# A change to a kernel

A Trainium2 kernel in raw Bass. Each change is traced through the code before it is run; then its result is given, and at the end why.

## The inputs

From the reference program:

~~~python
D_MODEL = 2048
BATCH = 1
SEQ = 256
DEPTH = 1
DEC_BATCH = 8
DEC_SEQ = 4
PAST_LEN = 256
PAGE_SIZE = 128
HEAD_DIM = 128
N_HEADS = D_MODEL // HEAD_DIM
H_A = N_HEADS // 2
H_M = N_HEADS - H_A
W_A = H_A * HEAD_DIM
W_M = H_M * HEAD_DIM
MIX_WIDTH = W_A + W_M
QK_M = 2 * W_M
N_IN = 3 * W_A + H_A + QK_M + 2 * W_M + 2 * H_M
D_FF = 128 * ((8 * D_MODEL // 3 + 127) // 128)
CONV_W = 4
MLSTM_CHUNK = 64
Q_BLOCK = 128
EPS = 1e-6
ATTN_SCALE = HEAD_DIM ** -0.5
kernel_name = 'fox_mlstm_parallel_heads_macaron_step'
~~~

The reference program's inputs, by name, type and shape:

~~~text
x_prompt: float32 [1, 256, 2048]
x_sample: float32 [8, 4, 2048]
cache_k: float32 [1, 20, 128, 8, 128]
cache_v: float32 [1, 20, 128, 8, 128]
cache_logf: float32 [1, 20, 128, 8]
state_conv: float32 [1, 8, 3, 2048]
state_C: float32 [1, 8, 8, 128, 128]
state_n: float32 [1, 8, 8, 128]
state_m: float32 [1, 8, 8]
page_table: int32 [8, 2]
g_ffn1: float32 [1, 2048]
w1_gate: float32 [1, 2048, 5504]
w1_up: float32 [1, 2048, 5504]
w1_down: float32 [1, 5504, 2048]
g_mix: float32 [1, 2048]
w_in: float32 [1, 2048, 7192]
b_fox_f: float32 [1, 8]
b_m_i: float32 [1, 8]
b_m_f: float32 [1, 8]
conv_w: float32 [1, 4, 2048]
conv_b: float32 [1, 2048]
g_q: float32 [1, 128]
g_k: float32 [1, 128]
g_out_a: float32 [1, 8, 128]
g_out_m: float32 [1, 8, 128]
w_out: float32 [1, 2048, 2048]
g_ffn2: float32 [1, 2048]
w2_gate: float32 [1, 2048, 5504]
w2_up: float32 [1, 2048, 5504]
w2_down: float32 [1, 5504, 2048]
~~~

## The kernel

This version passes the check below. Parts that the changes do not touch are left out, as marked.

~~~python
from contextlib import ExitStack
import concourse.bass as bass
from concourse import mybir
from concourse.alu_op_type import AluOpType as ALU
F32 = mybir.dt.float32
F32R = mybir.dt.float32r
I32 = mybir.dt.int32
ACT = mybir.ActivationFunctionType
AX = mybir.AxisListType
P = 128
D = 2048
KD = D // P
TP = 256
NB = 8
TS = 4
SM = NB * TS
T = TP + SM
H = 8
HD = 128
NPG = 2
# ... lines 21 to 30 left out
UW = 1024
SLOTS = 4
NBANK = 8
# ... lines 34 to 36 left out
TT = [(0, P), (1, P), (2, SM)]
class Group:
    def __init__(self, turn, index, nk, real, tiles):
        self.turn, self.index, self.real, self.tiles = turn, index, real, tiles
        self.turns = nk // SLOTS
        self.width = P * len(tiles)
def plan():
    turn, index, out = 0, 0, {}
# ... lines 45 to 51 left out
        for name, count, nk, real, tiles in part:
# ... lines 53 to 56 left out
def build(nc, A, O):
# ... lines 58 to 60 left out
    def sem(name):
        if name not in sems:
            sems[name] = ctx.enter_context(nc.semaphore(name))
        return sems[name]
    def area(side):
        scope = ExitStack()
        return scope, lambda name, shape, dt=F32: scope.enter_context(nc.sbuf_tensor(name, shape, dt, side=side))
# ... lines 68 to 75 left out
    ident, ones = t_("ident", [P, P]), t_("ones", [P, P])
    upper = t_("upper", [P, P])
    neg_upper, neg_ones = t_("neg_upper", [P, P]), t_("neg_ones", [P, P])
# ... lines 79 to 87 left out
    vecs = t_("vecs", [P, 146])
    gq_scaled = t_("gq_scaled", [P, 1])
    w_gates = t_("w_gates", [P, KD, 3 * H])
    b_gates = t_("b_gates", [P, 3 * H])
    G = t_("G", [P, 3, 3 * H])
    LF = t_("LF", [P, 3, 2 * H])
    pages_sb = t_("pages_sb", [1, NB * NPG], I32)
# ... lines 95 to 98 left out
    xt = t_("xt", [P, 2, T])
    root, root_r = sq[0:H, :, :], sq_r[0:H, :, :]
    rs, rs_r = twin("left", t_, "rs", [P, 2, T])
    rsx = t_("rsx", [P, T])
    x_sq, x_acc = (sq[:, 0, :], sq[:, 1, :]), xt[:, 1, :]
    sq_ring = [sq[:, 0, :], sq[:, 1, :], xt[:, 0, :], xt[:, 1, :]]
    root_parts = rs_r[0:H, :, :], root_r
    gates_row = rs[0:3 * H, 0, :]
    ps = ctx.enter_context(nc.psum_tensor("ps", [P, NBANK, 512], F32))
    V_FFN, V_MIX, V_CB, V_CW, V_GQ, V_GK, V_GA, V_GM = (0, 32), 16, 48, 64, 128, 129, 130, 138
# ... lines 109 to 117 left out
    xm_hi, xm_lo = operand_memory("xm")
# ... lines 119 to 136 left out
    with scope_mixer:
        ya = m_("ya", [P, H, T])
        scope, l_ = area("left")
        with scope:
            qa, ka = l_("qa", [P, H, T]), l_("ka", [P, H, T])
            kn, vn = l_("kn", [P, 3, H * HD]), l_("vn", [P, 3, H * HD])
            mx, nmx, den, rden = (l_(n, [P, 2, 2]) for n in ("mx", "nmx", "den", "rden"))
            neg_c, neg_c_r = twin("left", l_, "neg_c", [H, TP])
            neg_c_parts = rs_r[0:H, 1, 0:TP], neg_c_r[:, :]
            page = l_("page", [P, 3, H * HD])
# ... lines 147 to 151 left out
            with scope_p:
                lt = p_("lt", [P, 3, 3, 2 * H])
                w_gates_hi, w_gates_lo = (p_(n, [P, KD, 3 * H], F32R) for n in ("w_gates_hi", "w_gates_lo"))
# ... lines 155 to 194 left out
    bank_done, banks_free = sem("bank_done"), sem("banks_free")
    small_loaded, pool_const = sem("small_loaded"), sem("pool_const")
    out_stored = sem("out_stored")
    G_A, G_M, G_O = groups["in_a"].index, groups["in_m"].index, groups["out"].index
    def wait_bank(eng, g, turn, gi, b):
        n = len(g.tiles)
        if b < n - 1:
            eng.wait_ge(bank_done, gi * (NBANK - 1) + (b + 1 if b < n - 2 else NBANK - 1))
# ... lines 203 to 205 left out
    def x_final(eng, i, t):
        if i == 0 and t < KD - 1:
            eng.wait_ge(sem("xT_copied"), t + 1)
        elif i == 0:
            eng.wait_ge(banks_free, NBANK)
        else:
            g = groups["down0b" if i == 1 else "out"]
            eng.wait_ge(banks_free, NBANK + g.index * NBANK + t + 1)
# ... lines 214 to 216 left out
    wi, wo = tiles_of(A["w_in"]), tiles_of(A["w_out"])
    @block.sync
    def _(sp):
        def load_turn(turn, slots, parts, fresh=False):
            for s in slots:
                if not fresh:
                    sp.wait_ge(w_hi_ready, turn * SLOTS + (s + 1 - SLOTS))
                    sp.wait_ge(w_lo_ready, turn * SLOTS + (s + 1 - SLOTS))
                for c, src in parts(s):
                    sp.dma_start(w_raw[:, s, c:c + src.shape[-1]], src).then_inc(w_loaded[s], 32 // len(parts(s)))
        def load_group(g, turn, unit_src, start=0):
            whole = g.real // SLOTS
            with sp.Fori(start, whole) as kt:
                load_turn(turn + kt, range(SLOTS), lambda s: unit_src(kt * SLOTS + s))
            if whole < g.turns:
                load_turn(turn + whole, range(SLOTS), lambda s: unit_src(min(whole * SLOTS + s, g.real - 1)))
        def load_swiglu(n):
# ... lines 234 to 245 left out
            with sp.Fori(0, 2) as i:
                load_group(g, i * g.turns + g.turn, down(0, i * UW))
            g = groups[f"gu{n}b"]
            with sp.Fori(0, 5) as i:
                load_group(g, i * g.turns + g.turn, gate_up(i * 512 + CHUNK * P, 512))
            g = groups[f"down{n}b"]
            with sp.Fori(0, 2) as i:
                load_group(g, i * g.turns + g.turn, down(CHUNK, i * UW))
        for half in range(2):
            c = slice(half * D // 2, (half + 1) * D // 2)
            sp.dma_start(x_rows[:, 1, c], A["x_prompt"][0, P:2 * P, c]).then_inc(sem(f"x_loaded{half}"), 16)
# ... lines 257 to 264 stand in the diff
                meanwhile()
# ... lines 266 to 281 stand in the diff
                    sp.wait_ge(out_stored, 6 * 16)
                if 3 <= p < 6:
                    sp.wait_ge(sem("kpT_done"), 2 * (NB * NPG - 5 + p))
                if p == 6:
                    sp.wait_ge(sem("sT_done"), NB * NPG + 1)
                if p >= VRING:
                    sp.wait_ge(sem("sample_pv"), p - VRING + 1)
                load_page(A["cache_v"], p, v_page[p % VRING], sem(f"v_loaded{p % VRING}"))
        def state_traffic():
            sp.wait_ge(banks_free, NBANK + G_O * NBANK)
            def load_state(h):
                sp.dma_start(C[:, h % 2, :, :], A["state_C"][0, :, h, :, :].rearrange("b d e -> d b e")).then_inc(
# ... lines 294 to 296 left out
            for h in range(H):
                sp.wait_ge(sem("C_new"), 2 * (h + 1))
                sp.dma_start(O["C_sample"][0, :, h, :, :].rearrange("b d e -> d b e"), C[:, h % 2, :, :]).then_inc(
                    sem(f"C_stored{h % 2}"), 16)
                if h + 2 < H:
                    sp.wait_ge(sem(f"C_stored{h % 2}"), 16 * (h // 2 + 1))
# ... lines 303 to 309 stand in the diff
        load_turn(n_turns, range(2), lambda s: [(0, wd[1][s, :, 0:UW])])
        for s in range(2):
            sp.wait_ge(w_loaded[s], 32 * (n_turns + 1))
    SUM_QK, SUM_Y = 0, 16
    @block.gpsimd
    def _(pool):
        nc.gpsimd.memset(ones[:, :], 1.0).then_inc(pool_const, 1)
        nc.gpsimd.memset(ident[:, :], 0.0).then_inc(pool_const, 1)
# ... lines 318 to 332 left out
        def small(dst, src):
            pool.dma_start(dst, src).then_inc(small_loaded, 16)
# ... lines 335 to 346 left out
        for c, name in enumerate(("b_fox_f", "b_m_f", "b_m_i")):
            small(b_gates[:, c * H:(c + 1) * H], A[name].to_broadcast([P, H]))
        small(pages_sb[:, :], A["page_table"].rearrange("b n -> (b n)").unsqueeze(0))
        def store(dst, src):
            pool.dma_start(dst, src).then_inc(out_stored, 16)
        pool.wait_ge(small_loaded, 16 * 16)
        pool.wait_ge(banks_free, NBANK + G_A * NBANK)
        for p in range(NB * NPG):
            pid = pool.value_load(pages_sb[0:1, p:p + 1], min_val=0, max_val=A["cache_logf"].shape[1] - 1)
            pool.dma_start(lf_past[:, p, :], A["cache_logf"][0][bass.ds(pid, 1), :, :]
                           .rearrange("a s h -> (a s) h")).then_inc(sem("lf_past_loaded"), 16)
# ... lines 358 to 369 stand in the diff
        pool.dma_start(n_rows[:, 0, :], A["state_n"][0].rearrange("b h d -> (b h) d")).then_inc(sem("state_loaded"), 16)
        pool.dma_start(m0[:, :], A["state_m"][0].rearrange("b h -> h b")).then_inc(sem("state_loaded"), 16)
        for j in range(H, 2 * H):
            pool.wait_ge(sem("conv_used"), 2 * (j + 1))
            nc.gpsimd.tensor_scalar(ext[:, j, 0:T], ext[:, j, 0:T], SCALE, None, ALU.mult).then_inc(sem("km_ready"), 1)
        pool.wait_ge(sem("kmn_ready"), 6)
        pool.wait_ge(sem("nat_ready"), 1)
        for t, n in TT:
            k3 = kmn[0:n, t, :].rearrange("p (h d) -> p h d", h=H)
            nc.gpsimd.tensor_tensor(k3, k3, nat[0:n, 3 + t, :].unsqueeze(2).to_broadcast([n, H, HD]),
# ... lines 380 to 414 left out
        for kind in ("C_stored", "Cp_stored"):
            for b in range(2):
                pool.wait_ge(sem(f"{kind}{b}"), 16 * (H // 2))
# ... lines 418 to 422 left out
    def _(act):
        def split_hi(turn, slot, width):
# ... lines 425 to 427 left out
            nc.scalar.copy(w_hi[:, slot, 0:width], w_raw[:, slot, 0:width]).then_inc(w_hi_ready, 1)
        def split_turns(g, turn, n, after):
            with act.Fori(1, n) as kt:
                for s in range(SLOTS):
                    split_hi(turn + kt, s, g.width)
            split_pair(turn + n, 0, after)
        def split_pair(turn, s, width):
            split_hi(turn, s, width)
            split_hi(turn, s + 1, width)
        def split_groups(g, n, after, last=False):
# ... lines 438 to 442 left out
                act.wait_ge(sem("sum_done"), i - 3)
# ... lines 444 to 447 left out
        def x_hi(i, t):
            x_final(act, i, t)
            gain = (V_FFN[0], V_MIX, V_FFN[1])[i] + t
            nc.scalar.activation(X_OP[i][0][:, t, :], X[:, t, :], ACT.Copy,
                                 scale=vecs[:, gain:gain + 1]).then_inc(sem("xn_hi"), 1)
# ... lines 453 to 459 left out
        def sqrt(i, out, src):
            act.wait_ge(sem("mean_ready"), i + 1)
            nc.scalar.activation(out, src, ACT.Sqrt).then_inc(sem("sqrt_ready"), 1)
# ... lines 463 to 482 left out
        def last_half(i, g, after):
            turn0 = g.turn + g.turns
# ... lines 485 to 493 left out
        def swiglu(n):
            gate = mem[n]["gate"]
            for part in "cab":
# ... lines 497 to 508 left out
                with act.Fori(0, NGRP[part]) as i:
                    turn0 = i * g.turns + g.turn
# ... lines 511 to 521 left out
        act.dma_start(g1_rows[:, :], A["g_ffn1"].rearrange("l (r p) -> (l r) p", p=P)).then_inc(sem("g1_loaded"), 16)
        for half in range(2):
            c = slice(half * D // 2, (half + 1) * D // 2)
            act.dma_start(x_rows[:, 0, c], A["x_prompt"][0, 0:P, c]).then_inc(sem(f"x_loaded{half}"), 16)
            act.dma_start(x_rows[0:SM, 2, c], A["x_sample"].rearrange("b t d -> (b t) d")[:, c]).then_inc(
                sem(f"x_loaded{half}"), 16)
        g = groups["gu0c"]
        act.wait_ge(sem("g1_ready"), 1)
        for pair in range(2):
            x_hi(0, 2 * pair)
            x_hi(0, 2 * pair + 1)
            split_pair(0, 2 * pair, g.width)
        swiglu(0)
        g = groups["in_a"]
# ... lines 536 to 557 stand in the diff
            for q, c0, c1 in ((0, 0, P), (1, P, 384)):
                nc.scalar.activation(Sm[:, b, c0:c1], Sm[:, b, c0:c1], ACT.Exp, bias=nmx[:, b, q:q + 1],
                                     accum_out=den[:, b, q:q + 1]).then_inc(sem("p_exp"), 1)
        def pt_copy(h):
            act.wait_ge(sem("pt_done"), h + 1)
            if h >= 2:
                act.wait_ge(sem("o_done"), h - 1)
            nc.scalar.copy(PT[:, h % 2, :], ps[:, 2 + h % 2, 0:384]).then_inc(sem("pt_ready"), 1)
        def keys_copy(p):
            act.wait_ge(sem("kpT_done"), 2 * p + 1)
            if p >= 2:
                act.wait_ge(sem("sT_done"), p - 1)
            nc.scalar.copy(kpT[:, p % 2, 0:512], ps[:, 5, :]).then_inc(sem("kpT_lo"), 1)
# ... lines 571 to 581 left out
        nc.scalar.copy(PTs[:, :], ps[:, 0, :]).then_inc(sem("sample_pT_ready"), 1)
# ... lines 583 to 585 left out
        nc.scalar.activation(em_row[:, :], m_row[:, :], ACT.Exp, scale=-1.0).then_inc(sem("rows_exp"), 1)
        nc.scalar.activation(ws_row[:, 0:TP], r_row[:, 0:TP], ACT.Exp, bias=nR_row[:, TP - 1:TP]).then_inc(sem("rows_exp"), 1)
        nc.scalar.activation(ws_row[:, TP:T], ws_row[:, TP:T], ACT.Exp).then_inc(sem("rows_exp"), 1)
        nc.scalar.activation(s_rows[:, 0, :], s_rows[:, 0, :], ACT.Exp).then_inc(sem("rows_exp"), 1)
# ... lines 590 to 604 left out
        act.wait_ge(banks_free, NBANK + G_O * NBANK)
        for i in range(6):
            t, half, n = i // 2, i % 2, TT[i // 2][1]
            act.wait_ge(sem("kmT_done"), i + 1)
            nc.scalar.copy(kmn[0:n, t, half * 512:half * 512 + 512], ps[0:n, i, :]).then_inc(sem("kmn_ready"), 1)
# ... lines 610 to 614 left out
        nc.scalar.activation(Ws[:, :, :], Ws[:, :, :], ACT.Exp).then_inc(sem("ws_exp"), 1)
        for h in range(H):
# ... lines 617 to 625 left out
            nc.scalar.copy(em_all[:, h % 2, :], ps[:, 6, 0:TP]).then_inc(sem("em_ready"), 1)
# ... lines 627 to 629 left out
            nc.scalar.copy(Cp[:, h % 2, :], ps[:, 7, 0:HD]).then_inc(sem("Cp_ready"), 1)
# ... lines 631 to 633 left out
            nc.scalar.copy(n_rows[0:SM, h % 2, :], ps[0:SM, 7, TP + NB:TP + NB + HD]).then_inc(sem("qC_rows"), 1)
# ... lines 635 to 645 left out
        for i in range(12):
            if i % 2 == 0:
                act.wait_ge(sem("y_rows_done"), i + 1)
                t, n = TT[i // 4]
                nc.scalar.copy(y_rows[0:n, t, (i % 4) * 512:(i % 4 + 1) * 512], ps[0:n, i % 4, :]).then_inc(sem("y_rows_ready"), 1)
    @block.vector
    def _(dve):
        chain = [0]
        def link(ins):
            chain[0] += 1
            ins.then_inc(sem("dve_chain"), 1)
            dve.wait_ge(sem("dve_chain"), chain[0])
# ... lines 658 to 661 left out
        def split_turns(g, turn, n, after):
            with dve.Fori(1, n) as kt:
                for s in range(SLOTS):
                    split_lo(turn + kt, s, g.width)
            split_pair(turn + n, 0, after)
        def split_pair(turn, s, width):
            split_lo(turn, s, width)
            split_lo(turn, s + 1, width)
        def rsqrt_mean(i, y, v, tmp, src, width):
            nc.vector.tensor_scalar(v, src, 1.0 / width, EPS, ALU.mult, ALU.add).then_inc(sem("mean_ready"), 1)
            dve.wait_ge(sem("sqrt_ready"), i + 1)
            link(nc.vector.reciprocal(y, y))
            link(nc.vector.tensor_tensor(tmp, y, y, ALU.mult))
            link(nc.vector.scalar_tensor_tensor(tmp, v, -0.5, tmp, ALU.mult, ALU.mult))
# ... lines 676 to 682 stand in the diff
            return nc.vector.tensor_tensor(lo, x, hi.bitcast(F32), ALU.subtract)
        def operand_lo(t, dst_hi, dst_lo):
            dve.wait_ge(sem("xn_hi"), 32 + t + 1)
            nc.vector.tensor_tensor(dst_lo[:, t, :], xt[:, t % 2, :], dst_hi[:, t, :].bitcast(F32),
                                    ALU.subtract).then_inc(sem("xn_ready"), 1)
        def x_lo(i, t):
            dve.wait_ge(sem("xn_hi"), (0, 16, 48)[i] + t + 1)
            gain = (V_FFN[0], V_MIX, V_FFN[1])[i] + t
            hi, lo = X_OP[i]
            nc.vector.scalar_tensor_tensor(lo[:, t, :], X[:, t, :], vecs[:, gain:gain + 1], hi[:, t, :].bitcast(F32),
                                           ALU.mult, ALU.subtract).then_inc(sem("xn_ready"), 1)
        def x_add(i, t):
            dve.wait_ge(sem("x_squared"), KD * i + t + 1)
            if t >= 2:
                dve.wait_ge(sem("x_added"), (KD - 1) * i + t - 1)
            if t >= 1:
                nc.vector.tensor_tensor(x_acc, x_acc, x_sq[t % 2], ALU.add).then_inc(sem("x_added"), 1)
        def first_group(i, g):
# ... lines 701 to 717 left out
            if i == 0:
                dve.wait_ge(sem("vecT_done"), 1)
                link(nc.vector.tensor_copy(vecs[:, KD:146], ps[:, 6, KD:146]))
                nc.vector.tensor_scalar(gq_scaled[:, :], vecs[:, V_GQ:V_GQ + 1], SCALE, None, ALU.mult).then_inc(
# ... lines 722 to 724 left out
        def last_half(i, g, scale, after):
            turn0 = g.turn + g.turns
# ... lines 727 to 740 left out
        def swiglu(n):
            hid_hi, hid_lo = mem[n]["hid"]
            gate, up = mem[n]["gate"], mem[n]["up"]
            for part in "cab":
                g = groups[f"gu{n}{part}"]
                t0, f0, nj = TILE0[f"gu{n}{part}"], HID0[part], len(g.tiles) // 2
                def scaled(i, turn0):
                    for j in range(nj):
                        wait_bank(dve, g, turn0, i + g.index, 2 * j)
                        nc.vector.tensor_tensor(gate[:, j, :], ps[:, 2 * j, 0:T], rsx[:, :], ALU.mult).then_inc(
                            sem("gate_scaled"), 1)
                        wait_bank(dve, g, turn0, i + g.index, 2 * j + 1)
# ... lines 753 to 778 left out
                with dve.Fori(0, NGRP[part]) as i:
                    turn0 = i * g.turns + g.turn
# ... lines 781 to 797 left out
        def residual(g, half, scale):
            for b in range(NBANK):
                wait_bank(dve, g, half * g.turns + g.turn, half + g.index, b)
                x = X[:, half * NBANK + b, :]
                nc.vector.scalar_tensor_tensor(x, ps[:, b, 0:T], scale, x, ALU.mult, ALU.add).then_inc(banks_free, 1)
# ... lines 803 to 826 left out
        nc.vector.tensor_copy(vecs[:, 0:KD], ps[:, 0, 0:KD]).then_inc(sem("g1_ready"), 1)
        dve.wait_ge(sem("g1_ready"), 1)
        for t in range(KD):
# ... lines 830 to 833 left out
            else:
                ins.then_inc(banks_free, NBANK)
        x_lo(0, 0)
        x_lo(0, 1)
        split_pair(0, 0, g.width)
        x_lo(0, 2)
        x_lo(0, 3)
        split_pair(0, 2, g.width)
        swiglu(0)
        first_group(1, groups["in_a"])
        link(nc.vector.tensor_copy(w_gates_hi[:, :, :], w_gates[:, :, :]))
        nc.vector.tensor_tensor(w_gates_lo[:, :, :], w_gates[:, :, :], w_gates_hi[:, :, :].bitcast(F32),
# ... lines 846 to 890 stand in the diff
            b = h % 2
            if h >= 2:
                dve.wait_ge(sem("pt_done"), h - 1)
            for q, c0, c1 in ((0, 0, P), (1, P, 384)):
                link(nc.vector.tensor_tensor(Sm[:, b, c0:c1], ps[:, b, c0:c1], mask_q[:, c0:c1], ALU.add))
                link(nc.vector.tensor_reduce(mx[:, b, q:q + 1], Sm[:, b, c0:c1], AX.X, ALU.max))
            nc.vector.tensor_scalar(nmx[:, b, :], mx[:, b, :], -1.0, None, ALU.mult).then_inc(sem("s_masked"), 1)
# ... lines 898 to 907 left out
        def keys_copy(p):
            dve.wait_ge(sem("kpT_done"), 2 * p + 2)
# ... lines 910 to 912 left out
        def queries_apart(b):
            if b >= 2:
                dve.wait_ge(sem("sT_done"), NPG * (b - 1))
            nc.vector.tensor_tensor(
                qz[:, b % 2, :].rearrange("p (h g q) -> p h g q", h=H, g=H),
                qa[:, :, TP + b * TS:TP + (b + 1) * TS].unsqueeze(1).to_broadcast([P, H, H, TS]),
                one_hot[:, :, :].unsqueeze(3).to_broadcast([P, H, H, TS]), ALU.mult).then_inc(sem("qz_ready"), 1)
        dve.wait_ge(sem("qk_normed"), 2 * H)
# ... lines 921 to 935 left out
        dve.wait_ge(sem("lf_past_loaded"), 16 * NB * NPG)
        dve.wait_ge(sem("sT_done"), NB * NPG)
        for c in range(NPG):
            last = nc.vector.tensor_scalar(
# ... lines 940 to 942 left out
        last.then_inc(sem("nl_ready"), 1)
        dve.wait_ge(sem("sT_done"), NB * NPG + 1)
# ... lines 945 to 967 left out
        for half in range(2):
# ... lines 969 to 992 left out
        ins = nc.vector.tensor_copy(s_rows[:, 2, :], em_row[:, TP:T])
# ... lines 994 to 1046 left out
        for i in range(6):
            t, half, n = i // 2, i % 2, TT[i // 2][1]
# ... lines 1049 to 1069 left out
        def queries_by_sequence(h):
# ... lines 1071 to 1074 left out
            nc.vector.tensor_tensor(
                qw_apart[h % 2][:, :, :].rearrange("p b (g t) -> p b g t", g=NB),
                qw[:, h, :].rearrange("p (g t) -> p g t", g=NB).unsqueeze(1).to_broadcast([P, NB, NB, TS]),
                one_hot[:, :, :].unsqueeze(3).to_broadcast([P, NB, NB, TS]), ALU.mult).then_inc(sem("qw_apart"), 1)
        queries_by_sequence(0)
        for h in range(H):
            b = h % 2
            dve.wait_ge(sem("sm_done"), h + 1)
            nc.vector.tensor_tensor(Wt[:, b, :], ps[:, 1, 0:384], mask_t[:, :], ALU.add).then_inc(sem("e_logits"), 1)
# ... lines 1084 to 1089 left out
            for c in range(2):
                x = C[:, b, 4 * c:4 * c + 4, :]
                nc.vector.tensor_tensor(x, x, ps[:, 3 + c, :].rearrange("p (b e) -> p b e", b=4), ALU.add).then_inc(sem("C_new"), 1)
# ... lines 1093 to 1096 left out
            nc.vector.tensor_tensor(n_new[:, 1:1 + NB, h], n_new[:, 1:1 + NB, h], ps[:, 7, 256:256 + NB],
                                    ALU.add).then_inc(sem("n_new_ready"), 1)
# ... lines 1099 to 1114 left out
        for kind in ("C_stored", "Cp_stored"):
            for b in range(2):
                dve.wait_ge(sem(f"{kind}{b}"), 16 * (H // 2))
        dve.wait_ge(sem("sum_done"), SUM_Y + 2 * H)
        link(rsqrt_mean(3, root, rs[0:H, :, :], xt[0:H, :, :], ps[0:H, 1:3, 0:T], HD))
        parts(root, *root_parts).then_inc(sem("root_ready"), 1)
        for j in range(KD + 1):
            if j < KD:
# ... lines 1123 to 1125 left out
                gain = vecs[:, (V_GA if j < H else V_GM) + j % H:(V_GA if j < H else V_GM) + j % H + 1]
# ... lines 1127 to 1133 left out
        last_half(2, groups["out"], 1.0, groups["gu1c"].width)
        dve.wait_ge(out_stored, 12 * 16)
        swiglu(1)
        for i in range(12):
            if i % 2 == 1:
                dve.wait_ge(sem("y_rows_done"), i + 1)
                t, n = TT[i // 4]
                nc.vector.tensor_copy(y_rows[0:n, t, (i % 4) * 512:(i % 4 + 1) * 512], ps[0:n, i % 4, :]).then_inc(sem("y_rows_ready_v"), 1)
# ... lines 1142 to 1148 stand in the diff
                pe.wait_ge(x_ready[0], kt * SLOTS + (x_ready[1] + slots[-1] + 1))
                for b, c in enumerate(g.tiles):
                    if first and pair == 0:
                        pe.wait_ge(banks_free, gi * NBANK + (b + 1))
                    out = ps[:, b, 0:T]
                    for s in slots:
                        hi, lo, k = w_hi[:, s, c:c + P], w_lo[:, s, c:c + P], kt * SLOTS + s
                        mm(out, hi, x_hi[:, k, :], start=first and pair == 0 and s == slots[0], stop=False)
                        mm(out, hi, x_lo[:, k, :], start=False, stop=False)
                        ins = mm(out, lo, x_hi[:, k, :], start=False, stop=last and pair == 1 and s == slots[-1])
                    if b == len(g.tiles) - 1:
# ... lines 1160 to 1165 stand in the diff
            with pe.Fori(1, g.turns - 1) as kt:
                turn_products(g, turn0, gi, kt, x_hi, x_lo, False, False, x_ready)
            turn_products(g, turn0, gi, g.turns - 1, x_hi, x_lo, False, True, x_ready)
        def first_group(i, g, x_hi, x_lo, x_ready):
            turn_products(g, g.turn, g.index, 0, x_hi, x_lo, True, False, x_ready)
            with pe.Fori(1, g.turns - 1) as kt:
                turn_products(g, g.turn, g.index, kt, x_hi, x_lo, False, False, x_ready)
            if i == 0:
                pe.wait_ge(small_loaded, 16 * 16)
                tr(ps[:, 6, 0:P], vec_rows[:, 0, :], ident[:, :])
                tr(ps[:, 6, P:P + 18], vec_rows[0:18, 1, :], ident[0:18, 0:18]).then_inc(sem("vecT_done"), 1)
            pe.wait_ge(banks_free, NBANK + g.index * NBANK)
            pe.wait_ge(sem("x_added"), (KD - 1) * (i + 1))
# ... lines 1179 to 1186 left out
        def sums(i, bank, stop_start):
            pe.wait_ge(sem("sq_ready"), i + 1)
            mm(ps[:, bank, 0:T], ones[:, :], sq_ring[i % 4], start=stop_start[0],
               stop=stop_start[1]).then_inc(sem("sum_done"), 1)
        def spread_row(out, h, parts, start=True):
            mm(out, sel[:, h, :], parts[0], start=start, stop=False)
            return mm(out, sel[:, h, :], parts[1], start=False, stop=True)
        def head_sums(i0, bank, heads):
            for j in heads:
                pe.wait_ge(sem("sq_ready"), i0 + j + 1)
                mm(ps[0:H, bank + j // H, 0:T], one_hot[:, j % H, :], sq_ring[(i0 + j) % 4], start=j % H == 0,
                   stop=j % H == H - 1).then_inc(sem("sum_done"), 1)
        def head_spread(bank, used, used0, n):
            pe.wait_ge(sem("root_ready"), n + 1)
            for j in range(2 * H):
                if j >= 2:
                    pe.wait_ge(sem(used), used0 + j - 1)
                spread_row(ps[:, bank + j % 2, 0:T], j % H, [x[:, j // H, :] for x in root_parts]).then_inc(
                    sem("spread_done"), 1)
        def swiglu(n):
            x, hid = mem[n]["x"], mem[n]["hid"]
            xr, hr = (sem("xn_ready"), 48 * n), sem("hid_ready")
# ... lines 1209 to 1215 left out
        tr(ps[:, 0, 0:KD], g1_rows[:, :], ident[0:KD, 0:KD]).then_inc(sem("g1T_done"), 1)
        for t in range(KD):
            pe.wait_ge(sem(f"x_loaded{t // 8}"), 48)
            if t >= 7:
                pe.wait_ge(sem("xT_copied"), t - 6)
            for r, n in TT:
                ins = tr(ps[:, 1 + t % 7, r * P:r * P + n], x_rows[0:n, r, t * P:(t + 1) * P], ident[0:n, 0:n])
                if t == 0 and r == 0:
                    ins.then_inc(w_used, 2)
            ins.then_inc(sem("xT_done"), 1)
        swiglu(0)
# ... lines 1227 to 1248 stand in the diff
                if read:
                    pe.wait_ge(sem(read), i + 1)
# ... lines 1251 to 1268 stand in the diff
            for q, c0, c1 in ((0, 0, P), (1, P, 384)):
                out, n = ps[:, h % 2, c0:c1], c1 - c0
                mm(out, qa[:, h, q * P:(q + 1) * P], ka[:, h, 0:n], start=True, stop=False)
                ins = spread_row(out, h, [x[:, 0:n] for x in neg_c_parts], start=False)
            ins.then_inc(sem("s_done"), 1)
        def probs_t(h):
# ... lines 1275 to 1287 left out
        def keys_t(p):
            pe.wait_ge(sem(f"page_loaded{p % 3}"), 16 * (p // 3 + 1))
# ... lines 1290 to 1292 left out
            for half in range(2):
# ... lines 1294 to 1296 left out
                ins.then_inc(sem("kpT_done"), 1)
        def page_scores(p):
# ... lines 1299 to 1302 left out
            r, col = b % 4 * SM, b // 4 * 256 + c * P
# ... lines 1304 to 1325 left out
        add = dict(start=False, stop=True, skip_group_check=True)
# ... lines 1327 to 1364 left out
        for bank, up, one, up4 in ((3, neg_upper, neg_ones, neg_upper4), (4, upper, ones, upper4)):
# ... lines 1366 to 1409 left out
        add = dict(start=False, skip_group_check=True)
# ... lines 1411 to 1492 left out
def kernel(**inputs):
# ... lines 1494 to 1497 left out
    arrays, A, O = {}, {}, {}
    for name, value in inputs.items():
        a = _np.ascontiguousarray(value)
        arrays[f"in_{name}"] = a
        A[name] = nc.dram_tensor(f"in_{name}", a.shape, mybir.dt.from_np(a.dtype), kind="ExternalInput").ap()
    for name, shape in _OUTS:
        O[name] = nc.dram_tensor(f"out_{name}", shape, F32, kind="ExternalOutput").ap()
# ... lines 1505 to 1507 left out
~~~

## The check

Each version is built for the chip and then run in the instruction-level simulator with its race detector on. The run must end, and the outputs must be finite and agree with the reference within bounds. A version can fail by a data race, a semaphore race, a deadlock, NaN or inf, wrong values, a read of memory that it has not written, or a refusal by the build. The simulator fills memory that was never written with NaN and refuses most reads of bytes that still belong to an earlier tile.

## Change 1, to the kernel above

~~~diff
--- before.py
+++ after.py
@@ -257,8 +257,14 @@
         load_swiglu(0)
         def columns(w, col, n):
             return lambda k: [(0, w[k, :, bass.ds(col, n)])]
-        def load_mixer(name, count, w, col, meanwhile=None):
+        def load_mixer(name, count, w, col, meanwhile=None, before_last=None):
             g = groups[name]
+            if before_last:
+                with sp.Fori(0, count - 1) as i:
+                    load_group(g, i * g.turns + g.turn, columns(w, i * g.width + col, g.width))
+                before_last()
+                load_group(g, g.turn + (count - 1) * g.turns, columns(w, (count - 1) * g.width + col, g.width))
+                return
             if meanwhile:
                 for kt in range(2):
                     load_turn(g.turn + kt, range(SLOTS), lambda s: columns(w, col, g.width)(kt * SLOTS + s))
@@ -266,16 +272,18 @@
                 load_group(g, g.turn, columns(w, col, g.width), start=2)
             with sp.Fori(1 if meanwhile else 0, count) as i:
                 load_group(g, i * g.turns + g.turn, columns(w, i * g.width + col, g.width))
-        def load_pages():
+        def load_page(cache, p, dst, loaded):
+            pid = sp.value_load(pages_sb[0:1, p:p + 1], min_val=0, max_val=cache.shape[1] - 1)
+            sp.dma_start(dst, cache[0][bass.ds(pid, 1), :, :, :].rearrange("a s h d -> (a s) (h d)")).then_inc(
+                loaded, 16)
+        def load_first_pages():
             sp.wait_ge(small_loaded, 16 * 16)
             sp.wait_ge(banks_free, NBANK + G_A * NBANK)
-            def load_page(cache, p, dst, loaded):
-                pid = sp.value_load(pages_sb[0:1, p:p + 1], min_val=0, max_val=cache.shape[1] - 1)
-                sp.dma_start(dst, cache[0][bass.ds(pid, 1), :, :, :].rearrange("a s h d -> (a s) (h d)")).then_inc(
-                    loaded, 16)
-            for p in range(NB * NPG):
-                if p >= 3:
-                    sp.wait_ge(sem("kpT_done"), 2 * (p - 2))
+            for p in range(3):
+                load_page(A["cache_k"], p, page[:, p, :], sem(f"page_loaded{p}"))
+        def load_pages():
+            for p in range(3, NB * NPG):
+                sp.wait_ge(sem("kpT_done"), 2 * (p - 2))
                 load_page(A["cache_k"], p, page[:, p % 3, :], sem(f"page_loaded{p % 3}"))
             for p in range(NB * NPG):
                 if p == 0:
@@ -303,7 +311,7 @@
                     load_state(h + 2)
                 sp.wait_ge(sem("Cp_ready"), h + 1)
                 sp.dma_start(O["C_prompt"][0, 0, h, :, :], Cp[:, h % 2, :]).then_inc(sem(f"Cp_stored{h % 2}"), 16)
-        load_mixer("in_a", 4, wi, 0)
+        load_mixer("in_a", 4, wi, 0, before_last=load_first_pages)
         load_mixer("in_m", 4, wi, COL_M, load_pages)
         load_mixer("out", 2, wo, 0, state_traffic)
         load_swiglu(1)
@@ -358,12 +366,12 @@
         pool.wait_ge(sem("lf_ready"), 1)
         store(O["logf_prompt"][0, 0].rearrange("(t p) h -> p t h", p=P), LF[:, 0:2, 0:H])
         store(O["logf_sample"][0].rearrange("b t h -> (b t) h"), LF[0:SM, 2, 0:H])
+        pool.wait_ge(sem("kn_ready"), 6)
+        store(O["k_prompt"][0, 0].rearrange("(t p) h d -> p t (h d)", p=P), kn[:, 0:2, :])
+        store(O["k_sample"][0].rearrange("b t h d -> (b t) (h d)"), kn[0:SM, 2, :])
         pool.wait_ge(sem("vn_ready"), 6)
         store(O["v_prompt"][0, 0].rearrange("(t p) h d -> p t (h d)", p=P), vn[:, 0:2, :])
         store(O["v_sample"][0].rearrange("b t h d -> (b t) (h d)"), vn[0:SM, 2, :])
-        pool.wait_ge(sem("kn_ready"), 6)
-        store(O["k_prompt"][0, 0].rearrange("(t p) h d -> p t (h d)", p=P), kn[:, 0:2, :])
-        store(O["k_sample"][0].rearrange("b t h d -> (b t) (h d)"), kn[0:SM, 2, :])
         pool.wait_ge(sem("ya_ready"), H + 1)
         pool.wait_ge(out_stored, 6 * 16)
         pool.dma_start(conv_rows[0:24, :], A["state_conv"][0].rearrange("b r c -> (b r) c")).then_inc(sem("state_loaded"), 16)
@@ -536,22 +544,49 @@
         first_group(1, g)
         split_pair(g.turn + g.turns, 0, g.width)
         split_pair(g.turn + g.turns, 2, g.width)
-        split_turns(g, g.turn + g.turns, 3 * g.turns, UW)
-        split_pair(g.turn + 4 * g.turns, 2, UW)
-        def natural(dst, made, name):
-            for i in range(6):
-                t, half, n = i // 2, i % 2, TT[i // 2][1]
-                act.wait_ge(sem(made), i + 1)
-                nc.scalar.copy(dst[0:n, t, half * 512:half * 512 + 512], ps[0:n, 2 + i, :]).then_inc(sem(name), 1)
-        for j in range(2 * H):
-            act.wait_ge(banks_free, NBANK + G_M * NBANK)
+        def head_square(j):
             square(SUM_QK + j, (qa if j < H else ka)[:, j % H, :])
-            if j == H - 1:
-                act.wait_ge(sem("abs_ready"), 1)
-                nc.scalar.activation(lt[:, 1, :, :], lt[:, 0, :, :], ACT.Exp, scale=-1.0).then_inc(sem("abs_exp"), 1)
-        sqrt(2, root, rs[0:H, :, :])
-        natural(vn, "vT_done", "vn_ready")
-        natural(kn, "kT_done", "kn_ready")
+        def natural_copy(dst, bank, i, made, name):
+            t, half, n = i // 2, i % 2, TT[i // 2][1]
+            act.wait_ge(sem(made), i + 1)
+            nc.scalar.copy(dst[0:n, t, half * 512:half * 512 + 512], ps[0:n, bank, :]).then_inc(sem(name), 1)
+        for i in range(1, 4):
+            turn0 = g.turn + i * g.turns
+            for kt in range(g.turns):
+                if kt >= 1:
+                    split_pair(turn0 + kt, 2, g.width)
+                if i == 1 and kt == 2:
+                    act.wait_ge(sem("abs_ready"), 1)
+                    nc.scalar.activation(lt[:, 1, :, :], lt[:, 0, :, :], ACT.Exp, scale=-1.0).then_inc(sem("abs_exp"), 1)
+                if i == 1 and kt == 3:
+                    head_square(2)
+                    head_square(3)
+                if i == 2 and kt == 1:
+                    act.wait_ge(banks_free, NBANK + (g.index + 2) * NBANK)
+                    head_square(6)
+                    head_square(7)
+                if i == 2 and kt == 2:
+                    head_square(10)
+                    head_square(11)
+                if i == 3 and kt == 0:
+                    for j in range(4):
+                        act.wait_ge(banks_free, NBANK + (g.index + 2) * NBANK + j + 1)
+                        head_square(12 + j)
+                split_pair(turn0 + kt + 1, 0, g.width if (i, kt) != (3, g.turns - 1) else UW)
+                if i == 1 and kt >= 2:
+                    head_square(4 * kt - 8)
+                    head_square(4 * kt - 7)
+                if i == 2 and kt == 1:
+                    head_square(8)
+                    head_square(9)
+                if i == 3 and kt == 0:
+                    sqrt(2, root, rs[0:H, :, :])
+                if i == 3 and kt == 2:
+                    for k in range(6):
+                        natural_copy(kn, 6 + k % 2, k, "kT_done", "kn_ready")
+            split_pair(turn0 + g.turns, 2, g.width if i < 3 else UW)
+        for i in range(6):
+            natural_copy(vn, 2 + i, i, "vT_done", "vn_ready")
         def p_exp(h):
             act.wait_ge(sem("s_masked"), h + 1)
             b = h % 2
@@ -676,7 +711,7 @@
             return nc.vector.scalar_tensor_tensor(y, tmp, 1.5, y, ALU.add, ALU.mult)
         def head_norm(j, x, gain):
             dve.wait_ge(sem("spread_done"), j + 1)
-            bank = j % 2 + (0 if j < 2 * H else 1)
+            bank = j % 2 + (6 if j < 2 * H else 1)
             return lambda out: nc.vector.scalar_tensor_tensor(out, x, gain, ps[:, bank, 0:T], ALU.mult, ALU.mult)
         def parts(x, hi, lo):
             link(nc.vector.tensor_copy(hi, x))
@@ -846,45 +881,77 @@
                                 ALU.subtract).then_inc(sem("w_gates_split"), 1)
         g = groups["in_a"]
         split_pair(g.turn + g.turns, 0, g.width)
-        for i in range(4):
-            if i >= 1:
-                split_turns(g, g.turn + i * g.turns, g.turns, g.width if i < 3 else UW)
+        e, a, z, gf = lt[:, 1, :, :], lt[:, 0, :, :], lt[:, 2, :, :], G[:, :, 0:2 * H]
+        def gates_to_rows():
+            dve.wait_ge(sem("gates_done"), 1)
+            nc.vector.tensor_tensor(gates_row[:, :], ps[0:3 * H, 6, 0:T], rsx[0:3 * H, :], ALU.mult).then_inc(
+                sem("gates_row_ready"), 1)
+        def gates_biased():
+            dve.wait_ge(sem("gates_t_done"), 1)
+            nc.vector.tensor_tensor(G[:, 0:2, :], ps[:, 7, 0:48].rearrange("p (t g) -> p t g", t=2),
+                                    b_gates[:, :].unsqueeze(1).to_broadcast([P, 2, 3 * H]), ALU.add)
+            link(nc.vector.tensor_tensor(G[0:SM, 2, :], ps[0:SM, 7, 48:72], b_gates[0:SM, :], ALU.add))
+            nc.vector.scalar_tensor_tensor(a, gf, -1.0, gf, ALU.mult, ALU.max).then_inc(sem("abs_ready"), 1)
+        def log1p_begin():
+            dve.wait_ge(sem("abs_exp"), 1)
+            link(nc.vector.tensor_scalar(a, e, 2.0, None, ALU.add))
+            link(nc.vector.reciprocal(a, a))
+            link(nc.vector.tensor_tensor(e, e, a, ALU.mult))
+            link(nc.vector.tensor_tensor(z, e, e, ALU.mult))
+            link(nc.vector.tensor_scalar(a, z, 1.0 / 17, None, ALU.mult))
+        def log1p_end():
+            for c in range(15, 1, -2):
+                link(nc.vector.scalar_tensor_tensor(a, a, 1.0 / c, z, ALU.add, ALU.mult))
+            link(nc.vector.scalar_tensor_tensor(e, a, 1.0, e, ALU.add, ALU.mult))
+            link(nc.vector.tensor_scalar(z, gf, 0.0, None, ALU.min))
+            nc.vector.scalar_tensor_tensor(LF[:, :, :], e, -2.0, z, ALU.mult, ALU.add).then_inc(sem("lf_ready"), 1)
+        def head_roots():
+            dve.wait_ge(sem("sum_done"), SUM_QK + 2 * H)
+            link(rsqrt_mean(2, root, rs[0:H, :, :], xt[0:H, :, :], ps[0:H, 6:8, 0:T], HD))
+            parts(root, *root_parts).then_inc(sem("root_ready"), 1)
+        def k_norm(h):
+            head_norm(h, ka[:, h, :], vecs[:, V_GK:V_GK + 1])(ka[:, h, :]).then_inc(sem("qk_normed"), 1)
+        def q_norm(h):
+            head_norm(H + h, qa[:, h, :], gq_scaled[:, :])(qa[:, h, :]).then_inc(sem("qk_normed"), 1)
+        def in_a_out(i):
             for b in range(6):
                 wait_bank(dve, g, g.turn + i * g.turns, g.index + i, b)
                 dst, j = (qa, ka, ya)[(6 * i + b) // H], (6 * i + b) % H
                 nc.vector.tensor_tensor(dst[:, j, :], ps[:, b, 0:T], rsx[:, :], ALU.mult).then_inc(
                     banks_free, 1 if b < 5 else 3)
-            split_pair(g.turn + (i + 1) * g.turns, 2, g.width if i < 3 else UW)
-        dve.wait_ge(sem("gates_done"), 1)
-        nc.vector.tensor_tensor(gates_row[:, :], ps[0:3 * H, 2, 0:T], rsx[0:3 * H, :], ALU.mult).then_inc(
-            sem("gates_row_ready"), 1)
-        dve.wait_ge(sem("gates_t_done"), 1)
-        nc.vector.tensor_tensor(G[:, 0:2, :], ps[:, 3, 0:48].rearrange("p (t g) -> p t g", t=2),
-                                b_gates[:, :].unsqueeze(1).to_broadcast([P, 2, 3 * H]), ALU.add)
-        link(nc.vector.tensor_tensor(G[0:SM, 2, :], ps[0:SM, 3, 48:72], b_gates[0:SM, :], ALU.add))
-        gf = G[:, :, 0:2 * H]
-        nc.vector.scalar_tensor_tensor(lt[:, 0, :, :], gf, -1.0, gf, ALU.mult, ALU.max).then_inc(sem("abs_ready"), 1)
-        dve.wait_ge(sem("abs_exp"), 1)
-        e, a, z = lt[:, 1, :, :], lt[:, 0, :, :], lt[:, 2, :, :]
-        link(nc.vector.tensor_scalar(a, e, 2.0, None, ALU.add))
-        link(nc.vector.reciprocal(a, a))
-        link(nc.vector.tensor_tensor(e, e, a, ALU.mult))
-        link(nc.vector.tensor_tensor(z, e, e, ALU.mult))
-        link(nc.vector.tensor_scalar(a, z, 1.0 / 17, None, ALU.mult))
-        for c in range(15, 1, -2):
-            link(nc.vector.scalar_tensor_tensor(a, a, 1.0 / c, z, ALU.add, ALU.mult))
-        link(nc.vector.scalar_tensor_tensor(e, a, 1.0, e, ALU.add, ALU.mult))
-        link(nc.vector.tensor_scalar(z, gf, 0.0, None, ALU.min))
-        nc.vector.scalar_tensor_tensor(LF[:, :, :], e, -2.0, z, ALU.mult, ALU.add).then_inc(sem("lf_ready"), 1)
-        dve.wait_ge(sem("sum_done"), SUM_QK + 2 * H)
-        link(rsqrt_mean(2, root, rs[0:H, :, :], xt[0:H, :, :], ps[0:H, 0:2, 0:T], HD))
-        parts(root, *root_parts).then_inc(sem("root_ready"), 1)
-        for j in range(2 * H):
-            x = (qa if j < H else ka)[:, j % H, :]
-            gain = gq_scaled[:, :] if j < H else vecs[:, V_GK:V_GK + 1]
-            head_norm(j, x, gain)(x).then_inc(sem("qk_normed"), 1)
+        in_a_out(0)
+        split_pair(g.turn + g.turns, 2, g.width)
+        for i in range(1, 4):
+            turn0 = g.turn + i * g.turns
+            for kt in range(g.turns):
+                if kt >= 1:
+                    split_pair(turn0 + kt, 2, g.width)
+                if i == 1 and kt == 1:
+                    gates_to_rows()
+                if i == 1 and kt == 3:
+                    log1p_end()
+                if i == 3 and kt == 2:
+                    k_norm(6)
+                    k_norm(7)
+                    for h in range(4):
+                        q_norm(h)
+                if i == 3 and kt == 3:
+                    for h in range(4, H):
+                        q_norm(h)
+                split_pair(turn0 + kt + 1, 0, g.width if (i, kt) != (3, g.turns - 1) else UW)
+                if i == 1 and kt == 1:
+                    gates_biased()
+                if i == 1 and kt == 2:
+                    log1p_begin()
+                if i == 3 and kt == 0:
+                    head_roots()
+                if i == 3 and kt == 1:
+                    for h in range(6):
+                        k_norm(h)
+            in_a_out(i)
+            split_pair(turn0 + g.turns, 2, g.width if i < 3 else UW)
         dve.wait_ge(sem("c_done"), 1)
-        link(nc.vector.tensor_copy(neg_c[:, :], ps[0:H, 1, 0:TP]))
+        link(nc.vector.tensor_copy(neg_c[:, :], ps[0:H, 6, 0:TP]))
         parts(neg_c[:, :], *neg_c_parts).then_inc(sem("neg_c_ready"), 1)
         def s_mask(h):
             dve.wait_ge(sem("s_done"), h + 1)
@@ -1142,7 +1209,7 @@
     @block.tensor
     def _(pe):
         mm, tr = nc.tensor.matmul, nc.tensor.transpose
-        def turn_products(g, turn0, gi, kt, x_hi, x_lo, first, last, x_ready):
+        def turn_products(g, turn0, gi, kt, x_hi, x_lo, first, last, x_ready, between=None):
             for pair in range(2):
                 slots = [s for s in (2 * pair, 2 * pair + 1) if not (last and 0 < g.real % SLOTS <= s)]
                 pe.wait_ge(w_lo_ready, (turn0 + kt) * SLOTS + (2 * pair + 2))
@@ -1160,6 +1227,8 @@
                         ins.then_inc(w_used, 1)
                     elif last and pair == 1:
                         ins.then_inc(bank_done, 1 if b < len(g.tiles) - 2 else NBANK + 1 - len(g.tiles))
+                    if between:
+                        between(2 * kt + pair, b)
         def group_products(g, i, x_hi, x_lo, x_ready):
             turn0, gi = i * g.turns + g.turn, i + g.index
             turn_products(g, turn0, gi, 0, x_hi, x_lo, True, False, x_ready)
@@ -1227,22 +1296,76 @@
         g = groups["in_a"]
         xr = (sem("xn_ready"), 16)
         first_group(1, g, xm_hi, xm_lo, xr)
-        with pe.Fori(1, 4) as i:
-            group_products(g, i, xm_hi, xm_lo, xr)
+        lf = lambda t, kind, n=P: LF[0:n, t, kind * H:(kind + 1) * H]
+        def gates():
+            pe.wait_ge(sem("w_gates_split"), 1)
+            for k in range(KD):
+                out = ps[0:3 * H, 6, 0:T]
+                mm(out, w_gates_hi[:, k, :], xm_hi[:, k, :], start=k == 0, stop=False)
+                mm(out, w_gates_hi[:, k, :], xm_lo[:, k, :], start=False, stop=False)
+                ins = mm(out, w_gates_lo[:, k, :], xm_hi[:, k, :], start=False, stop=k == KD - 1)
+            ins.then_inc(sem("gates_done"), 1)
+        def gates_to_columns():
+            pe.wait_ge(sem("gates_row_ready"), 1)
+            for t, n in TT:
+                ins = tr(ps[0:n, 7, t * 3 * H:(t + 1) * 3 * H], gates_row[:, t * P:t * P + n], ident[0:3 * H, 0:3 * H])
+            ins.then_inc(sem("gates_t_done"), 1)
+        def k_spread(h):
+            if h == 0:
+                pe.wait_ge(sem("root_ready"), 1)
+            if h >= 2:
+                pe.wait_ge(sem("qk_normed"), h - 1)
+            spread_row(ps[:, 6 + h % 2, 0:T], h, [x[:, 1, :] for x in root_parts]).then_inc(sem("spread_done"), 1)
+        def q_spread(h):
+            pe.wait_ge(sem("qk_normed"), H + h - 1)
+            if 4 <= h < 6:
+                pe.wait_ge(sem("kn_ready"), h + 1)
+            spread_row(ps[:, 6 + h % 2, 0:T], h, [x[:, 0, :] for x in root_parts]).then_inc(sem("spread_done"), 1)
+        def k_natural(i):
+            (t, n), half = TT[i // 2], i % 2
+            if i < 2:
+                pe.wait_ge(sem("qk_normed"), H + 3 + i)
+            else:
+                pe.wait_ge(sem("kn_ready"), i - 1)
+            for j in range(4):
+                ins = tr(ps[0:n, 6 + i % 2, j * P:(j + 1) * P], ka[:, 4 * half + j, t * P:t * P + n], ident[:, :])
+            ins.then_inc(sem("kT_done"), 1)
+        def c_sums():
+            pe.wait_ge(sem("qk_normed"), 2 * H - 1)
+            mm(ps[0:H, 6, 0:P], lf(0, 0), neg_upper[:, :], start=True, stop=True)
+            mm(ps[0:H, 6, P:TP], lf(0, 0), neg_ones[:, :], start=True, stop=False)
+            mm(ps[0:H, 6, P:TP], lf(1, 0), neg_upper[:, :], start=False, stop=True).then_inc(sem("c_done"), 1)
+        def beside_g1(step, b):
+            if step == 1 and b == 5:
+                gates()
+            if step == 2 and b == 5:
+                gates_to_columns()
+            if step >= 5 and b == 5:
+                head_sums(SUM_QK, 6, range(2 * step - 10, 2 * step - 8))
+        def beside_g2(step, b):
+            if step == 0 and b == 5:
+                pe.wait_ge(sem("lf_ready"), 1)
+            if 2 <= step <= 4 and b == 5:
+                head_sums(SUM_QK, 6, range(2 * step + 2, 2 * step + 4))
+        def beside_g3(step, b):
+            if step == 0 and b == 5:
+                head_sums(SUM_QK, 6, range(12, 2 * H))
+            if step == 3:
+                k_spread(b)
+            if step == 4 and b < 2:
+                k_spread(6 + b)
+            if step == 4 and b >= 2:
+                q_spread(b - 2)
+            if step == 5:
+                k_natural(b)
+            if step == 6 and b < 4:
+                q_spread(4 + b)
+            if step == 6 and b == 4:
+                c_sums()
+        for i, beside in ((1, beside_g1), (2, beside_g2), (3, beside_g3)):
+            for kt in range(g.turns):
+                turn_products(g, g.turn + i * g.turns, g.index + i, kt, xm_hi, xm_lo, kt == 0, kt == g.turns - 1, xr, beside)
         pe.wait_ge(banks_free, NBANK + G_M * NBANK)
-        pe.wait_ge(sem("w_gates_split"), 1)
-        for k in range(KD):
-            gates = ps[0:3 * H, 2, 0:T]
-            mm(gates, w_gates_hi[:, k, :], xm_hi[:, k, :], start=k == 0, stop=False)
-            mm(gates, w_gates_hi[:, k, :], xm_lo[:, k, :], start=False, stop=False)
-            ins = mm(gates, w_gates_lo[:, k, :], xm_hi[:, k, :], start=False, stop=k == KD - 1)
-        ins.then_inc(sem("gates_done"), 1)
-        head_sums(SUM_QK, 0, range(0, 4))
-        pe.wait_ge(sem("gates_row_ready"), 1)
-        for t, n in TT:
-            ins = tr(ps[0:n, 3, t * 3 * H:(t + 1) * 3 * H], gates_row[:, t * P:t * P + n], ident[0:3 * H, 0:3 * H])
-        ins.then_inc(sem("gates_t_done"), 1)
-        head_sums(SUM_QK, 0, range(4, 2 * H))
         def natural(src, bank0, made, read=None):
             for i in range(6):
                 (t, n), half = TT[i // 2], i % 2
@@ -1251,18 +1374,9 @@
                 for j in range(4):
                     ins = tr(ps[0:n, bank0 + i, j * P:(j + 1) * P], src(4 * half + j, t * P, n), ident[:, :])
                 ins.then_inc(sem(made), 1)
-        pe.wait_ge(sem("abs_ready"), 1)
         natural(lambda h, c, n: ya[:, h, c:c + n], 2, "vT_done")
-        head_spread(0, "qk_normed", 0, 0)
-        pe.wait_ge(sem("qk_normed"), 2 * H)
-        natural(lambda h, c, n: ka[:, h, c:c + n], 2, "kT_done", "vn_ready")
-        pe.wait_ge(sem("lf_ready"), 1)
-        lf = lambda t, kind, n=P: LF[0:n, t, kind * H:(kind + 1) * H]
-        mm(ps[0:H, 1, 0:P], lf(0, 0), neg_upper[:, :], start=True, stop=True)
-        mm(ps[0:H, 1, P:TP], lf(0, 0), neg_ones[:, :], start=True, stop=False)
-        mm(ps[0:H, 1, P:TP], lf(1, 0), neg_upper[:, :], start=False, stop=True).then_inc(sem("c_done"), 1)
         pe.wait_ge(sem("neg_c_ready"), 1)
-        pe.wait_ge(sem("kn_ready"), 6)
+        pe.wait_ge(sem("vn_ready"), 6)
         def scores(h):
             if h >= 2:
                 pe.wait_ge(sem("s_masked"), h - 1)
~~~

### Trace

1. Hunks in order.
 - SP `load_mixer`: gains `before_last`; the last in_a group is loaded after a callback.
 - SP `load_page`/`load_first_pages`/`load_pages`: key pages 0..2 go into `page[:, 0..2]` (`page_loaded0..2`) before in_a group 3; the rest stay in `load_pages`.
 - Pool: the k stores now precede the v stores (`kn_ready`, `vn_ready`, `out_stored`).
 - ACT: in_a groups 1..3 are unrolled, with head squares, the gate Exp, `sqrt(2)` and the `kn` copies (banks 6, 7) between splits; the `vn` copies (banks 2..7) follow.
 - DVE `head_norm`: banks 6/7 replace 0/1 for j < 16.
 - DVE in_a: gates (banks 6, 7), log1p, roots and norms move between splits; `neg_c` is read from bank 6 instead of bank 1.
 - PE: `between` callback; gates, sums, spreads, k transposes and c sums use banks 6 and 7 beside groups 1..3; then `natural` for v in banks 2..7.

2. SP. Do the early pages overwrite live bytes? `load_first_pages` keeps `small_loaded` 16*16 and `banks_free >= NBANK + G_A * NBANK`, the two waits the old loader used. Pages 0..2 are first uses, needing no `kpT_done`; p = 3 waits for 2. The last group's column is `3 * g.width`, its turn `g.turn + 3 * g.turns`: the same as i = 3 in the loop. Closed.

3. Pool. `kn_ready` 6 now comes before `vn_ready` 6, as ACT produces them. Six stores still precede `out_stored` 6*16. Closed.

4. Gates, PE group 1 (`g.turns` = 16/4 = 4, steps 0..7). Is bank 6 free at step 1? Step 0 waits `banks_free` up to `gi * NBANK + 6`, reached only by group 0's last evacuation, which reads `rsx`; the norm work that made `rsx` is past. At step 1, `w_used` is incremented by the b = 5 matmul before `gates()`. DVE at kt = 1 splits slots 2, 3, waits `gates_done`, and writes `gates_row` before the split that needs step 2. PE step 2 waits `gates_row_ready`, and transposes into bank 7. DVE then splits (step 2's `w_used` is already out) and reads bank 7. No cycle.

5. Squares and sums. Is `qa` written before `head_square(0)`? PE step 0 waited on group 0's evacuations; `gates_done`, `abs_ready` and ACT follow. Squares 6, 7 wait `NBANK + (g.index + 2) * NBANK`, group 1 complete. Squares 12..15 wait one more each; bank j of group 2 is tile 12 + j, `ka` head 4 + j. Right.
 Sums: steps 5, 6, 7 of group 1 take 0..5; steps 2, 3, 4 of group 2 take 6..11; step 0 of group 3 takes 12..15. The ring wait is `sum_done >= i - 3`: square 4 needs sum 0 (step 5), square 10 needs sum 6 (group 2, step 2, which ACT's kt = 1 squares feed). Square 12 needs 9, available after group 2. Bank 7 is restarted by sum 8, after PE waited `lf_ready`, so after DVE read the gate columns. Closed.

6. Roots. `head_roots` waits `sum_done` 16 and reads `ps[0:H, 6:8, 0:T]`; ACT's `sqrt` comes after its turn-1 split, which needs only step 0. PE's next write to banks 6/7 is `k_spread(0)`, behind `root_ready`. Closed.

7. Spreads, group 3. Step 3: `k_spread(0..5)`; h >= 2 waits `qk_normed >= h - 1`, the norm that read the same bank. DVE's `k_norm(0..5)` follow a split needing step 2. Step 4: k 6, 7 wait 5, 6; `q_spread(0)` waits 7, `q_spread(3)` waits 10. DVE's kt = 2 block supplies these after a split needing step 3. Closed.

8. Step 5: `k_natural(0)` waits 11, which is `q_norm(2)`, bank 6; `k_natural(1)` waits 12, bank 7; i = 2..5 wait `kn_ready` 1..4. ACT's `kn` copies follow a split needing step 4. Step 6: `q_spread(4)` waits `kn_ready` 5, the copy i = 4 out of bank 6; `q_spread(5)` waits 6; `q_spread(6)` waits 13 = `q_norm(4)`, on DVE behind a split needing step 5. No cycle.

9. `c_sums` at step 6, b = 4 waits `qk_normed >= 15`, so `q_norm(6)` has read bank 6. It writes `ps[0:H, 6, 0:256]` and increments `c_done`. Its second `start=True` clears written-bits but not data, so columns 0..127 keep their values (the Trainium skill's PSUM page). Nothing wrong in the write.

10. When is that result consumed? DVE after group 3's products: `in_a_out(3)`, then `split_pair(turn0 + g.turns, 2, UW)`, then `dve.wait_ge(sem("c_done"), 1)`, then `tensor_copy(neg_c[:, :], ps[0:H, 6, 0:TP])`. The read is thus behind the last `banks_free` increment and two split instructions.

11. Who writes bank 6 next? PE after step 7: `pe.wait_ge(banks_free, NBANK + G_M * NBANK)`, met by the last op of `in_a_out(3)`, before the DVE read. Then `natural(lambda h, c, n: ya[:, h, c:c + n], 2, "vT_done")` with `read=None`, so `if read:` adds no wait. i = 0..3 fill banks 2..5 with 16 transposes; i = 4 is `TT[2]`, n = 32, writing `ps[0:32, 6, 0:512]`. This covers `ps[0:8, 6, 0:256]`.

12. Does another wait order the two? `pe.wait_ge(sem("neg_c_ready"), 1)` is the only PE wait tied to the `neg_c` copy, and it stands after `natural`. PE executes nothing but transposes between `banks_free` and the bank 6 write. DVE's `c_done` wait orders the read after `c_sums` only. ACT's `vn` copies read banks behind `vT_done` and hold nothing back. So the DVE read and the PE write of the same bytes are unordered. The removed code had c in bank 1, outside 2..7, and after the v transposes.

13. Consequence. The PSUM page calls a TensorE write against a VectorE read in one bank × quadrant a collision, wrong data included; if PE arrives first, `neg_c` takes v values. Bank 7 (i = 5) is safe: its last reader, `q_norm(7)`, precedes `in_a_out(3)` on DVE, and banks 2..5 are released by `banks_free`.

14. Weighing. No wait cycle, unwritten read or illegal operand appears in the printed lines. The one fault, present on every schedule as a missing order, is the v transpose into bank 6 against the `neg_c` copy out of bank 6. Wrong scores may follow, but the race detector should report the pair first. Forecast: a data race in PSUM bank 6.

Verdict before the run: it fails with a data race (chance of passing: 4 in 100).

### Result

The version failed with a data race.

~~~text
PsumBankConflict: PSUM bank conflict (core 0): DVE READ(ps) and the earlier PE WRITE(ps) both use PSUM bank 6, partitions 0-31, and nothing orders them: the earlier instruction is PE instruction #7543 and engine DVE is only synchronized with PE instructions through #7523.
Prior Instruction I-10313 :  PE Matmult out=[dt.float32@ps_set+3456:[[4096, 32], [1, 128]]] in=[dt.float32@ident_set:[[128, 128], [1, 128]], dt.float32@ya_set+1120:[[2304, 128], [1, 32]]] start_tensor_calc=True stop_tensor_calc=True is_transpose=True tile_size=(128, 32) tile_position=(0, 0)  update:S[vT_done]++1
Current Instruction I-5117 : DVE TensorCopy wait:S[c_done]>=1 out=[dt.float32@neg_c_set:[[256, 8], [1, 256]]] in=[dt.float32@ps_set+3072:[[4096, 8], [1, 256]]]  update:S[dve_chain]++1
~~~

## Trying a fix

Steps 11 and 12 found this: PE #7543 (`I-10313`, `vT_done`) is the 32-row v transpose into bank 6, and `I-5117`, waiting `c_done`, is the `neg_c` copy. DVE knows PE only through #7523. The existing `neg_c_ready` wait must precede `natural`.

~~~diff
--- before.py
+++ after.py
@@ -1375,6 +1375,6 @@
                     ins = tr(ps[0:n, bank0 + i, j * P:(j + 1) * P], src(4 * half + j, t * P, n), ident[:, :])
                 ins.then_inc(sem(made), 1)
+        pe.wait_ge(sem("neg_c_ready"), 1)
         natural(lambda h, c, n: ya[:, h, c:c + n], 2, "vT_done")
-        pe.wait_ge(sem("neg_c_ready"), 1)
         pe.wait_ge(sem("vn_ready"), 6)
         def scores(h):
~~~

`neg_c_ready` follows the linked bank 6 copy on DVE, so every v transpose now follows that read. DVE reaches it after `in_a_out(3)` and a split whose weights SP loads before the remaining pages; neither needs `vT_done`, and ACT's splits precede its `vn` copies, so no wait cycle appears. No space or count changes. The remaining risk is a second fault hidden behind the first, likely in left-out lines. Chance of passing: 86 in 100.

The patched version passed the check.

The run confirms that the moved wait leaves no reported race or deadlock; the patched version was not run on a chip. The patch cures the fault and keeps the whole change. It gives up the overlap of the `neg_c` copy and its `parts` with the transposes into banks 2 to 5, which do not need that order. A wait inside `natural` just before i = 4 would be the narrower mend.

## Why change 1 failed

The deciding rule, from the message and the Trainium skill's PSUM page, is that two engines' accesses to one bank and quadrant must be ordered, whatever the columns. Before the change c lay in bank 1, outside `natural`'s banks 2..7, and was computed after both natural passes.

A chip would be exposed too: the PSUM page reports an error and wrong data on overlap. Not run on a chip.

The trace in hindsight. The forecast was right, by the right cause. Steps 10 to 12 decided it.

One detail of step 7 is off: the counts 5 and 6 that `k_spread(6)` and `k_spread(7)` wait for come from `k_norm(4)` and `k_norm(5)` in DVE's kt = 1 block, not from the kt = 2 block; the closing stands.

The waits inside the split instructions, on which the absence of a wait cycle in the trace and in the fix rests, are in left-out lines.

The patched version keeps the early page loads, the interleaved sums, spreads and k transposes of steps 2 to 9, so its pass supports those closings in the simulator. Step 4's claim that `rsx` was finished by then rests on left-out lines of `first_group`.

To carry over. When a result moves into a PSUM bank that a later TensorE pass fills, check that the pass's first write to that bank is ordered after the result's last reader, by a wait of its own or through other waits; a wait on bank evacuations says nothing of a read issued after them.
